# A change to a kernel

A Trainium2 kernel in raw Bass. Each change is traced through the code before it is run; then its result is given, and at the end why.

## The inputs

From the reference program:

~~~python
D_MODEL = 1024
BATCH = 1
SEQ = 512
DEPTH = 1
CHUNK = 64
N_META = 16
D_CONV = D_MODEL // 4
CONV_WIDTH = 31
N_Q_HEADS = 8
N_KV_HEADS = 2
HEAD_DIM = 64
D_ATTN = N_Q_HEADS * HEAD_DIM
D_KV = N_KV_HEADS * HEAD_DIM
WINDOW = 128
N_PREV_CHUNKS = WINDOW // CHUNK - 1
N_HGRN_HEADS = 4
HGRN_DIM = 64
D_HGRN = N_HGRN_HEADS * HGRN_DIM
D_MIX = D_CONV + D_ATTN + D_HGRN
IN_SPLITS = (2 * D_CONV, D_ATTN, D_KV, D_KV, D_HGRN, D_HGRN, D_HGRN, D_HGRN)
D_IN_PROJ = 2 * D_CONV + D_ATTN + 2 * D_KV + 4 * D_HGRN
N_GROUPS = 4
EXPERTS_PER_GROUP = 8
N_EXPERTS = N_GROUPS * EXPERTS_PER_GROUP
TOP_K = 2
D_EXPERT = D_MODEL // 4
EPS = 1e-6
kernel_name = "hymba_chunked_conv_swa_hgrn2_hmoe"
_drawn_inputs = setup_inputs
def setup_inputs(seed: int = 0) -> dict:
    key = jax.random.key(seed)
    ks = jax.random.split(key, 24)
    def n(k, shape, scale):
        return scale * jax.random.normal(k, shape, jnp.float32)
    return {
        "x": n(ks[0], (BATCH, SEQ, D_MODEL), 1.0),
        "meta_tokens": n(ks[1], (N_META, D_MODEL), 1.0),
        "mix_norm": 1.0 + n(ks[2], (DEPTH, D_MODEL), 0.02),
        "w_in": n(ks[3], (DEPTH, D_MODEL, D_IN_PROJ), D_MODEL ** -0.5),
        "conv_dw_w": n(ks[4], (DEPTH, CONV_WIDTH, D_CONV), CONV_WIDTH ** -0.5),
        "conv_dw_b": n(ks[5], (DEPTH, D_CONV), 0.02),
        "conv_ln_g": 1.0 + n(ks[6], (DEPTH, D_CONV), 0.02),
        "conv_ln_b": n(ks[7], (DEPTH, D_CONV), 0.02),
        "attn_sinks": n(ks[8], (DEPTH, N_Q_HEADS), 0.5),
        "hgrn_lb_logits": n(ks[9], (DEPTH, D_HGRN), 0.5),
        "hgrn_norm_g": 1.0 + n(ks[10], (DEPTH, D_HGRN), 0.02),
        "w_out": n(ks[11], (DEPTH, D_MIX, D_MODEL), D_MIX ** -0.5),
        "ffn_norm": 1.0 + n(ks[12], (DEPTH, D_MODEL), 0.02),
        "w_router_group": n(ks[13], (DEPTH, D_MODEL, N_GROUPS), D_MODEL ** -0.5),
        "b_router_group": n(ks[14], (DEPTH, N_GROUPS), 0.01),
        "w_router_expert": n(ks[15], (DEPTH, D_MODEL, N_EXPERTS), D_MODEL ** -0.5),
        "b_router_expert": n(ks[16], (DEPTH, N_EXPERTS), 0.01),
        "w_exp_gate": n(ks[17], (DEPTH, N_EXPERTS, D_MODEL, D_EXPERT), D_MODEL ** -0.5),
        "w_exp_up": n(ks[18], (DEPTH, N_EXPERTS, D_MODEL, D_EXPERT), D_MODEL ** -0.5),
        "w_exp_down": n(ks[19], (DEPTH, N_EXPERTS, D_EXPERT, D_MODEL), D_EXPERT ** -0.5),
        "final_norm": 1.0 + n(ks[20], (D_MODEL,), 0.02),
    }
def setup_inputs(seed=0):
    import zlib
    import numpy as np
    out = dict(_drawn_inputs(seed))
    spreads = {}
    factors = {'conv_ln_g': 9.369,
     'conv_ln_b': 3.949,
     'attn_sinks': 15.319,
     'hgrn_norm_g': 11.845,
     'b_router_group': 11.442,
     'b_router_expert': 12.745,
     'final_norm': 8.67,
     'ffn_norm': 2.673}
    for name, (base, spread) in spreads.items():
        noise = np.random.default_rng([zlib.crc32(name.encode()), seed]).standard_normal(out[name].shape)
        drawn = base * np.exp(spread * noise) if base else spread * noise
        out[name] = __import__('jax').numpy.asarray(drawn.astype(out[name].dtype))
    for name, factor in factors.items():
        out[name] = (out[name] * factor).astype(out[name].dtype)
    return out
~~~

## The kernel

This version passes the check below. Parts that the changes do not touch are left out, as marked.

~~~python
import numpy as np
import concourse.bass as bass
from concourse import mybir
from collections import namedtuple
from contextlib import ExitStack
F32 = mybir.dt.float32
I32 = mybir.dt.int32
U32 = mybir.dt.uint32
ALU = mybir.AluOpType
ACT = mybir.ActivationFunctionType
AX = mybir.AxisListType.X
P = 128
D = 1024
KT = D // P
SEQ = 512
NT = SEQ // P
META = 16
# ... lines 18 to 20 left out
HD = 64
NQ, NKV = 8, 2
NE, NG, EPG = 32, 4, 8
# ... lines 24 to 40 left out
ET = NT - 1
# ... lines 42 to 103 left out
K_ID = 0
# ... lines 105 to 111 left out
K_MASK = K_RESET + SEQ
# ... lines 113 to 119 left out
K_DEAD = K_MASK
# ... lines 121 to 125 left out
EDGE = META + 2 * P
# ... lines 127 to 161 left out
def trunk(nc, x, w_in, attn_sinks, w_out, ffn_norm, w_router_group, b_router_group, w_router_expert,
          b_router_expert, final_norm, w_exp, turned, params, table, normed, expert_out, resid, out):
    ctx = ExitStack()
    with ctx:
        def sb(name, shape, dt=F32, of=ctx):
            return of.enter_context(nc.sbuf_tensor(name, shape, dt))
        def sem(name):
            return ctx.enter_context(nc.semaphore(name))
        bank_pair = [ctx.enter_context(nc.psum_tensor(f"bank_pair{i}", [P, 1024], F32)) for i in range(4)]
        bank = [bank_pair[i // 2][:, i % 2 * 512:(i % 2 + 1) * 512] for i in range(8)]
# ... lines 172 to 174 left out
        cst = sb("cst", [P, K_ALL])
# ... lines 176 to 179 left out
        gathered = sb("gathered", [P, D])[:, :]
# ... lines 181 to 183 left out
        area_m = sb("area_m", [P, KT * SEQ])
        area_g = sb("area_g", [P, KT * D_IN])
        at = [0]
        def cut(area, n, shape=None):
            a = area[:, at[0]:at[0] + n]
            at[0] += n
            return a
# ... lines 191 to 193 left out
        xr = [kept[:, j * D:(j + 1) * D] for j in range(NT - 1)] + [xs[:, NT - 1, :]]
        hT = area_h[:, :].rearrange("p (k t) -> p k t", k=KT)
        mixT = area_m[:, :].rearrange("p (k t) -> p k t", k=KT)
        TT = META + SEQ
        raw = area_x[:, :].rearrange("p (k t) -> p k t", k=KT)
        warm = area_m[:, 0:3 * P]
        root = area_m[:, 2 * SEQ + 2 * TT:2 * SEQ + 3 * TT]
# ... lines 201 to 209 left out
        early_sums = area_g[:, at[0]:at[0] + 3 * PARTS]
        late_from = at[0] + 3 * PARTS
# ... lines 212 to 220 left out
        assert at[0] >= late_from
# ... lines 222 to 225 left out
        at[0] = KT * D_IN - (4 * SEQ + 2 * NT * KW + NT * P + P + KT)
        assert at[0] >= 7 * PIECE
# ... lines 228 to 233 left out
        vp = cut(area_g, NT * P).rearrange("p (j e) -> p j e", j=NT)
        vm = cut(area_g, P)
# ... lines 236 to 243 stand in the diff
        hgrn_cols = [w_in_sb[:, k, C_HQ:C_HQ + 1024] for k in range(3, 7)]
        k2 = hgrn_cols[0].rearrange("p (c i e) -> p c i e", c=NC_, i=2)
# ... lines 246 to 249 left out
        at[0] = 7 * KT * DE
# ... lines 251 to 257 left out
        assert at[0] <= KT * D_IN
        sig = area_m[:, 2 * SEQ:2 * SEQ + 2 * TT].rearrange("p (c t) -> p c t", c=2)
        ed = [area_m[:, 2 * SEQ:4 * SEQ].rearrange("p (c t) -> p c t", c=2),
              area_m[:, 4 * SEQ:6 * SEQ].rearrange("p (c t) -> p c t", c=2)]
# ... lines 262 to 270 left out
        ident = cst[:, K_ID:K_ID + P]
        eps = cst[:, K_EPS:K_EPS + 1]
        one = cst[:, K_ONE:K_ONE + 1]
        ss, rstd = stat[:, 0:5], stat[:, 5:10]
        d_cst, d_rest, d_par, d_sink = sem("d_cst"), sem("d_rest"), sem("d_par"), sem("d_sink")
        d_x = [sem(f"d_x{j}") for j in range(NT)]
        d_win = [sem(f"d_win{i}") for i in range(7)]
# ... lines 278 to 285 stand in the diff
        b_ready = sem("b_ready"); lev_d = sem("lev_d"); lev_e = sem("lev_e"); lev_w = sem("lev_w")
        kb_ready = sem("kb_ready"); kbT = sem("kbT"); k2_a = sem("k2_a")
        u_done = sem("u_done"); state_done = sem("state_done"); g_done = sem("g_done"); g_used = sem("g_used")
        o_done = sem("o_done"); o_taken = sem("o_taken"); osq_done = sem("osq_done"); ms_done = sem("ms_done"); orstd = sem("orstd"); y_h = sem("y_h")
        conv_done = sem("conv_done"); conv_means = sem("conv_means"); cen_done = sem("cen_done")
        conv_factor = sem("conv_factor"); cnorm = sem("cnorm"); y_c = sem("y_c")
        s_done = sem("s_done"); s_ready = sem("s_ready"); p_exp = sem("p_exp"); p_ready = sem("p_ready")
        pT = sem("pT"); pa_ready = sem("pa_ready"); pb_ready = sem("pb_ready"); pv = sem("pv"); y_a = sem("y_a")
        sums_ready = sem("sums_ready"); part_made = sem("part_made")
        first_copied = sem("first_copied"); parts_added = sem("parts_added"); first_out = sem("first_out")
# ... lines 296 to 302 left out
        xf = area_h[:, 0:NT * D].rearrange("p (j d) -> p j d", j=NT)
        xg = [xf[:, 2, :], gathered]
        x_picked = xg[0]
        assert PIECE == 2 * D and XS == 2
        xT = [area_m[:, i * KT * P:(i + 1) * KT * P].rearrange("p (k c) -> p k c", k=KT) for i in range(2)]
        yb = [area_m[:, 2 * KT * P + i * D:2 * KT * P + (i + 1) * D] for i in range(2)]
        sg, ab, aT = (cst[:, K_MEAN + i * P:K_MEAN + (i + 1) * P] for i in range(3))
        ye = [a[:, 0:NT * D].rearrange("p (j d) -> p j d", j=NT) for a in (slot_of[5], slot_of[4])]
        at[0] = 0
        NR = NG + NE
        late = area_m[:, 3 * D:4 * D]
# ... lines 314 to 318 left out
        assert at[0] <= D and 2 * NT * P == D
        early_slot = area_m[:, 0:2 * ET * ROWS_A].rearrange("p (i c) -> p i c", i=2 * ET)
        assert 2 * ET * ROWS_A <= ET * P
        at[0] = SEQ
        early_val, early_of = (cut(area_m, 2 * ET * SLOTS).rearrange("p (k j n) -> p k j n", k=2, j=ET) for _ in range(2))
        at[0] = 0
# ... lines 325 to 327 left out
        at[0] = 10
        gm, m1, m2, gsum, wd = (cut(stat, NT) for _ in range(5))
        gexp = cut(stat, NT * NG).rearrange("p (j n) -> p j n", j=NT)
        at[0] = K_DEAD + KT * NR + 4 * P
        logit = cut(cst, NT * NR).rearrange("p (j n) -> p j n", j=NT)
        t4, oh4 = (cut(cst, NT * NG).rearrange("p (j n) -> p j n", j=NT) for _ in range(2))
# ... lines 334 to 336 left out
        assert at[0] <= K_IOTA
        rank, sum3, sum3_late = ev, t32[:, 0, :], t32[:, 1, :]
        at[0] = K_RESET + P
# ... lines 340 to 342 left out
        assert at[0] <= K_MASK
        at[0] = NT * D
        falling, code, code_last, cap = (cut(area_h, NE) for _ in range(4))
        assert at[0] <= KT * (META + SEQ)
        at[0] = K_DEAD
# ... lines 348 to 363 left out
        assert at[0] <= K_DEAD + KT * NR + 4 * P
        mix_flat = cut(cst, NT * P)
        mix = mix_flat.rearrange("p (j c) -> p j c", j=NT)
# ... lines 367 to 373 stand in the diff
        d_xg = [sem(f"d_xg{i}") for i in range(XS)]; d_sc = [sem(f"d_sc{i}") for i in range(2)]
        xT_made = sem("xT_made"); xT_lo = sem("xT_lo"); xT_hi = sem("xT_hi")
        gu_done = sem("gu_done"); sg_ready = sem("sg_ready"); act_ready = sem("act_ready")
        aT_made = sem("aT_made"); aT_ready = sem("aT_ready"); dn_done = sem("dn_done"); y_lo = sem("y_lo"); y_hi = sem("y_hi")
        nstep = sem("nstep"); diag_ready = sem("diag_ready"); first_sum = sem("first_sum")
        d_fill = sem("d_fill"); mix_made = sem("mix_made"); mix_turned = sem("mix_turned"); mix_ready = sem("mix_ready"); mixed = sem("mixed")
        picked_rows = sem("picked_rows"); rows_picked = sem("rows_picked")
        m_free = sem("m_free"); m_w = sem("m_w"); m_col = sem("m_col"); m_xg = sem("m_xg")
        m_xT = sem("m_xT"); m_xTr = sem("m_xTr"); m_gu = sem("m_gu"); m_sg = sem("m_sg"); m_act = sem("m_act")
        m_aT = sem("m_aT"); m_aTr = sem("m_aTr"); m_down = sem("m_down"); m_ylo = sem("m_ylo"); m_yhi = sem("m_yhi"); m_sc = sem("m_sc")
        summed = sem("summed"); ostat = sem("ostat"); o_ready = sem("o_ready"); d_out = sem("d_out")
        passed = sem("passed")
# ... lines 386 to 437 left out
        def mixer_sync(sp):
# ... lines 439 to 463 left out
            sp.dma_start(xr[ET], x[0, ET * P:, :]).then_inc(d_resid, 16)
# ... lines 465 to 481 left out
            sp.wait_ge(wr_ready, 1)
# ... lines 483 to 489 left out
            sp.dma_start(resid[ET * P:, :], xr[ET]).then_inc(d_spill, 16)
# ... lines 491 to 496 left out
        def mixer_scalar(act):
            an = [0]
            def step(ins):
                an[0] += 1
                ins.then_inc(a_step, 1)
                act.wait_ge(a_step, an[0])
# ... lines 503 to 505 left out
            for k in range(KT):
# ... lines 507 to 513 stand in the diff
            act.preload_act_table_set("sigmoid_and_others")
            def keys_out(half):
                for g in range(2):
                    for to in range(2):
                        dst, s = slice(to * HD, to * HD + HD), slice(g * HD, g * HD + HD)
                        src = half_of("k", half)[s, META * (1 - half):].rearrange("p (j t) -> p j t", j=2)
                        if half == 0:
                            meta_k = half_of("k", 0)[s, 0:META].unsqueeze(1).to_broadcast([HD, NT, META])
# ... lines 522 to 527 left out
            def first_copy(n):
                act.wait_ge(part_made, part_count(n, P1))
                nc.scalar.activation(head_of(n, 1), part_bank(n, "A")[:, lead_of(n):EDGE], ACT.Copy,
                                     scale=HD ** -0.5 if n[0] == "q" else 1.0).then_inc(first_copied, 1)
            def first_tile(n, func):
                act.wait_ge(part_made, part_count(n, P2))
                nc.scalar.activation(head_of(n, 0), part_bank(n, "A")[:, lead_of(n):EDGE], func,
                                     scale=HD ** -0.5 if n[0] == "q" else 1.0).then_inc(first_out, 1)
# ... lines 536 to 539 left out
            for i in range(2):
                act.wait_ge(hT_v, KT + 5 + 2 * (i + 1))
# ... lines 542 to 564 left out
            def values_out(i):
# ... lines 566 to 569 left out
                if i + 1 < NT:
                    nc.scalar.activation(vp[0:HD, i + 1, :], src[HD:P, 0:P], ACT.Copy).then_inc(a_step, 1); an[0] += 1
# ... lines 572 to 597 left out
            for j in range(1, NT):
                nc.scalar.activation(vp[HD:HD + META, j, :], src[0:META, 0:P], ACT.Copy).then_inc(a_step, 1); an[0] += 1
            nc.scalar.activation(vm[0:META, :], src[0:META, 0:P], ACT.Copy).then_inc(a_step, 1); an[0] += 1
            for ti in range(2):
                s = src[32 * ti + 32:32 * ti + 32 + META, :]
                nc.scalar.activation(v2m[0:META, ti, :], s[:, 0:HD], ACT.Copy).then_inc(a_step, 1); an[0] += 1
                last = nc.scalar.activation(v2m[HD:HD + META, ti, :], s[:, HD:P], ACT.Copy)
# ... lines 605 to 609 left out
            def keys_turned(half):
                for ti in range(2):
                    src = bank[5 + ti][half * HD:half * HD + HD, :].rearrange("p (r h e) -> p r h e", r=4, h=2)
                    for hp in range(2):
                        nc.scalar.activation(k2[hp * HD:hp * HD + HD, half::2, ti, :], src[:, :, hp, :], ACT.Copy).then_inc(k2_a, 1)
# ... lines 615 to 619 left out
            for hp in range(2):
                nc.scalar.activation(k2m[hp * HD:hp * HD + META, :, :], src[:, :, hp, :], ACT.Copy).then_inc(k2_a, 1)
# ... lines 622 to 625 left out
            nc.scalar.activation(osq, mixT[:, 0:2, :], ACT.Square).then_inc(conv_factor, 1)
# ... lines 627 to 631 left out
            for i in range(2):
                nc.scalar.activation(mixT[:, i, :], mixT[:, i, :], ACT.Silu, scale=cols[:, 72 + i:73 + i],
# ... lines 634 to 636 left out
            nc.scalar.activation(mixT[:, 6:8, :], mixT[:, 6:8, :], ACT.Silu).then_inc(y_c, 1)
            act.preload_act_table_set("natural_log_exp_and_others")
            def head_squares(ti):
                if ti == 0:
                    act.wait_ge(o_done, 1)
                    nc.scalar.activation(qf[:, ti, :], bank[7][:, :], ACT.Square).then_inc(osq_done, 1)
                    nc.scalar.activation(o_sb[:, ti, :], bank[7][:, :], ACT.Copy).then_inc(o_taken, 1)
                else:
# ... lines 645 to 651 stand in the diff
            def probs(u):
                act.wait_ge(s_ready, u + 1)
                i = u % 3
                for h in range(4):
                    lo = HD if u < 2 else 0
                    nc.scalar.activation(sc[i][:, h, lo:], sc[i][:, h, lo:], ACT.Exp, bias=mx[i][:, h:h + 1],
                                         accum_out=rs[i][:, h:h + 1]).then_inc(a_step, 1); an[0] += 1
                nc.scalar.activation(es[i], es[i], ACT.Exp).then_inc(p_exp, 1)
            def tile_a(u):
# ... lines 661 to 663 left out
                lo = META if u < 2 else HD + META
# ... lines 665 to 669 left out
            def heads_out(u):
# ... lines 671 to 673 left out
                    act.wait_ge(cnorm, 2)
                src = bank[4][:, 0:256].rearrange("p (i t) -> p i t", i=2)
# ... lines 676 to 682 stand in the diff
                act.wait_ge(xfT, 2 * j + 2)
                src = bank[TURN_BANK[j, 1]][:, :].rearrange("p (k t) -> p k t", k=4)
                nc.scalar.activation(mixT[:, 4:8, j * P:(j + 1) * P], src, ACT.Copy).then_inc(hfT_a, 1)
# ... lines 686 to 713 left out
            def weights():
                act.wait_ge(wdiff, 1)
                nc.scalar.activation(gexp, gexp, ACT.Exp).then_inc(wexp, 1)
                act.wait_ge(wdiff, 2)
                nc.scalar.activation(wd, wd, ACT.Exp).then_inc(wexp, 1)
                act.preload_act_table_set("silu_and_others")
            return weights
        def mixer_vector(dve):
            vn = [0]
            def step(ins):
                vn[0] += 1
                ins.then_inc(v_step, 1)
                dve.wait_ge(v_step, vn[0])
            def mark(ins):
                vn[0] += 1
# ... lines 729 to 737 stand in the diff
                    w = w_in_sb[:, k, C_GATE:C_GATE + 256]
                    V.tensor_scalar(w, w, cols[:, 62 + k:63 + k], None, ALU.mult).then_inc(gate_w, 1)
            def square_added(k):
                dve.wait_ge(squared, k + 1)
                if k >= 2:
                    dve.wait_ge(sq_added, k - 1)
                V.tensor_tensor(hT[:, 0, :], hT[:, 0, :], hT[:, k, :], ALU.add).then_inc(sq_added, 1)
# ... lines 745 to 764 left out
            def add_part(n, o):
# ... lines 766 to 776 left out
                if n[0] == "q":
                    V.scalar_tensor_tensor(out=dst, in0=part, scalar=HD ** -0.5, in1=other, op0=ALU.mult, op1=ALU.add).then_inc(parts_added, 1)
# ... lines 779 to 807 left out
            dve.wait_ge(root_ready, 1)
            for k in range(KT):
                V.scalar_tensor_tensor(out=hT[:, k, :], in0=raw[:, k, :], scalar=cols[:, 62 + k:63 + k], in1=root,
                                       op0=ALU.mult, op1=ALU.mult).then_inc(hT_v, 1)
            dve.wait_ge(product, made("gate1"))
            dve.wait_ge(hT_v, KT)
            lo, hi = slice(0, KH), slice(KH, KT)
            V.tensor_tensor(tw1, hT[:, lo, EDGE:], hT[:, lo, META:EDGE], ALU.subtract).then_inc(hT_v, 1)
            V.tensor_copy(tw2[:, :, 0:META], hT[:, lo, 0:META]).then_inc(hT_v, 1)
            dve.wait_ge(hT_v, KT + 1)
            V.tensor_tensor(tw2[:, :, META:], hT[:, hi, EDGE:], tw1, ALU.subtract).then_inc(hT_v, 1)
            V.tensor_tensor(tw3, hT[:, hi, EDGE:], hT[:, lo, EDGE:], ALU.subtract).then_inc(hT_v, 1)
            dve.wait_ge(hT_v, KT + 3)
            V.tensor_tensor(tw4, hT[:, hi, 0:EDGE], tw2, ALU.subtract).then_inc(hT_v, 1)
            for i in range(2):
                for h in range(2):
                    V.tensor_tensor(sig[:, i, half_cols(h)], half_of(f"gate{i}", h), root[:, half_cols(h)], ALU.mult).then_inc(hT_v, 1)
# ... lines 825 to 869 left out
            V.tensor_tensor(ed[0].rearrange("p i (c t) -> p i c t", t=CHUNK),
                            bc[:, :, :, CHUNK - 1:CHUNK].to_broadcast([P, 2, NC_, CHUNK]), bc, ALU.subtract).then_inc(lev_d, 1)
# ... lines 872 to 912 left out
            V.tensor_tensor(osq[:, 0, :], mixT[:, 0, :], mixT[:, 1, :], ALU.add).then_inc(conv_done, 1)
# ... lines 914 to 966 left out
            def hgrn_out(ti):
# ... lines 968 to 970 left out
                V.scalar_tensor_tensor(out=mixT[:, 6 + ti, :], in0=o_sb[:, ti, :], scalar=cols[:, 76 + ti:77 + ti],
                                       in1=mixT[:, 6 + ti, :], op0=ALU.mult, op1=ALU.mult).then_inc(y_h, 1)
            add_part("q1", C22)
            for n in range(2 * (nl + 1)):
# ... lines 975 to 979 left out
                if l == nl:
                    g, a = (v.rearrange("p (c t) -> p c t", t=CHUNK) for v in (bank[2 + n % 2][:, :], A[:, ti, :]))
                    V.tensor_tensor(a, g, m.unsqueeze(1).to_broadcast([P, NC_, CHUNK]), ALU.mult).then_inc(g_used, 1)
# ... lines 983 to 988 left out
                if n == MEANS_AT:
                    dve.wait_ge(conv_means, 1)
                    for i in range(2):
                        V.tensor_tensor(mixT[:, i, :], mixT[:, i, :], bank[7][:, :], ALU.subtract).then_inc(cen_done, 1)
# ... lines 993 to 997 left out
                if n == NORM_AT:
                    dve.wait_ge(conv_factor, 3)
                    for i in range(2):
                        V.tensor_tensor(mixT[:, i, :], mixT[:, i, :], ed[0][:, 0, :], ALU.mult).then_inc(cnorm, 1)
# ... lines 1002 to 1012 left out
            def normed_rows(j):
# ... lines 1014 to 1016 left out
                dve.wait_ge(fstat, j + 1)
                V.scalar_tensor_tensor(out=xf[:, j, :], in0=xr[j], scalar=rstd[:, j:j + 1], in1=gain,
                                       op0=ALU.mult, op1=ALU.mult).then_inc(xf_ready, 1)
            def router_half(j, n=0):
# ... lines 1021 to 1023 left out
                V.tensor_copy(dst, src).then_inc(hfT_v, 1)
# ... lines 1025 to 1031 left out
            def select(js, logits_in, n_logits):
                dve.wait_ge(logits, n_logits)
                for j in js:
                    dve.wait_ge(fstat, j + 1)
# ... lines 1036 to 1088 left out
            def early_rows():
# ... lines 1090 to 1098 left out
                V.tensor_tensor(early_slot, cst[:, K_IOTA:K_IOTA + ROWS_A].unsqueeze(1).to_broadcast(by_row),
                                early_row.rearrange("p k j -> p (k j)").unsqueeze(2).to_broadcast(by_row), ALU.is_equal).then_inc(match, 1)
# ... lines 1101 to 1104 left out
            def early_known():
                mark(V.tensor_tensor(rank[:, 0:ET, :], rank_early, code.unsqueeze(1).to_broadcast([P, ET, NE]), ALU.add))
# ... lines 1107 to 1115 left out
            for u in range(U):
# ... lines 1117 to 1128 left out
                else:
# ... lines 1130 to 1133 left out
                    if u + 2 < U:
                        biased(u + 2)
# ... lines 1136 to 1142 stand in the diff
                    router_half(0)
                if u >= 5 and u % 2 == 1:
                    normed_rows((u - 5) // 2)
# ... lines 1146 to 1153 stand in the diff
            dve.wait_ge(v_step, vn[0])
            step(V.tensor_tensor(sum3, both[:, 0, :], both[:, 1, :], ALU.add))
            mark(V.tensor_tensor(early_val, picked[:, :, 0:ET, 0:SLOTS],
                                 tok2[:, :, 0:ET].unsqueeze(3).to_broadcast([P, 2, ET, SLOTS]), ALU.mult))
# ... lines 1158 to 1169 left out
            V.tensor_tensor(gexp, logit[:, :, 0:NG], gm.unsqueeze(2).to_broadcast([P, NT, NG]), ALU.subtract).then_inc(wdiff, 1)
            V.tensor_tensor(wd, m2, m1, ALU.subtract).then_inc(wdiff, 1)
# ... lines 1172 to 1178 left out
            def sort_in():
# ... lines 1180 to 1197 left out
                V.tensor_tensor(rest_is.rearrange("p (e r) -> p e r", e=len(REST[0])),
                                cst[:, K_IOTA + 1:K_IOTA + 1 + ROWS_B].unsqueeze(1).to_broadcast(by_rest),
                                rest_rank.unsqueeze(2).to_broadcast(by_rest), ALU.is_equal).then_inc(rest_in, 1)
# ... lines 1201 to 1233 left out
            def places():
# ... lines 1235 to 1265 left out
                for k in range(2):
                    for j in range(0, NT, 2):
                        V.tensor_tensor(slot_is[:, k, j:j + 2, :], cst[:, K_IOTA:K_IOTA + P].unsqueeze(1).to_broadcast([P, 2, P]),
                                        row_f[:, k, j:j + 2].unsqueeze(2).to_broadcast([P, 2, P]), ALU.is_equal).then_inc(match, 1)
# ... lines 1270 to 1276 left out
            def spare_in():
                step(V.tensor_tensor(diag[0:NE, :], incl[0:NE, :], ident[0:NE, 0:NE], ALU.mult))
                step(V.tensor_reduce(incl_col[0:NE, :], diag[0:NE, :], AX, ALU.add))
                V.tensor_scalar(upto[0:NE, :], cst[0:NE, K_IOTA:K_IOTA + NE], incl_col[0:NE, :], None, ALU.is_ge).then_inc(order_in, 1)
            def spares():
# ... lines 1282 to 1284 left out
                dve.wait_ge(wexp, 1)
                step(V.tensor_reduce(gsum, gexp, AX, ALU.add))
                dve.wait_ge(wexp, 2)
# ... lines 1288 to 1304 left out
                dve.wait_ge(mix_turned, 2 + h)
                V.tensor_copy(gain_out[:, h * 512:(h + 1) * 512], bank[7][:, :]).then_inc(mix_ready, 1)
# ... lines 1307 to 1318 stand in the diff
                        ins = T.matmul(half_of(n, h), w_in_sb[:, k, COL[n]:COL[n] + P], raw[:, k, half_cols(h)],
                                       start=(k == 0), stop=(k == KT - 1))
                    if k == KT - 1:
                        ins.then_inc(product, 1)
                if k == KT - 3:
                    pe.wait_ge(d_cst, 16)
# ... lines 1325 to 1331 stand in the diff
                for h, t in enumerate((slice(0, cut_of("k")), slice(cut_of("k"), TT))):
                    ins = T.matmul(half_of("k", h), w_in_sb[:, k, C_K:C_K + P], hT[:, k, t], start=(k == 0), stop=(k == KT - 1))
            ins.then_inc(product, 1)
            def fast_part(n, o):
# ... lines 1336 to 1340 left out
                if o == P1:
                    pe.wait_ge(d_win[LOAD_OF["q" if n[0] == "q" else n]], 16)
                    w, h, out_b = w_lo[:, :, one], h_lo[:, :, first:EDGE], acc[0][:, first:EDGE]
                elif o == P6:
                    pe.wait_ge(hT_v, KT + 3)
                    pe.wait_ge(sums_ready, 4 * f + 4)
                    w, h, out_b = w_parts[f][:, 1], tw2[:, :, first:EDGE], acc[1][:, first:EDGE]
                elif o == P5:
                    if f == 0:
                        pe.wait_ge(evac, taken("k"))
                    w, h, out_b = w_parts[f][:, 0], tw1, acc[2][:, META:EDGE]
                elif o == P2:
                    pe.wait_ge(first_copied, f + 1)
                    w, h, out_b = w_hi[:, :, one], h_hi[:, :, first:EDGE], acc[0][:, first:EDGE]
                elif o == P7:
                    pe.wait_ge(hT_v, KT + 5)
                    pe.wait_ge(parts_added, added_count(n, U2))
                    w, h, out_b = w_lo[:, :, two], tw3, acc[1][:, META:EDGE]
                elif o == P3:
                    pe.wait_ge(parts_added, added_count(n, S15))
                    w, h, out_b = w_parts[f][:, 2], h_hi[:, :, EDGE:], acc[2][:, META:EDGE]
                else:
                    pe.wait_ge(parts_added, added_count(n, C22))
                    w, h, out_b = w_hi[:, :, two], tw4[:, :, first:EDGE], acc[1][:, first:EDGE]
                for k in range(KH):
                    ins = T.matmul(out_b, w[:, k, :], h[:, k, :], start=(k == 0 and o in (P1, P6, P5)), stop=(k == KH - 1),
# ... lines 1367 to 1494 left out
            def hgrn_means(ti):
                pe.wait_ge(osq_done, ti + 1)
                pe.wait_ge(o_taken, ti + 1)
                T.matmul(bank[7][:, :], cst[:, K_HEAD:K_HEAD + P], qf[:, ti, :], start=True, stop=True).then_inc(ms_done, 1)
            def turn(u):
# ... lines 1500 to 1505 left out
                for h in range(4):
                    T.transpose(bank[5][0:HD + META - lo, h * P:(h + 1) * P], sc[i][:, h, lo:HD + META], ident)
                    ins = T.transpose(bank[6][:, h * P:(h + 1) * P], sc[i][:, h, HD + META:], ident)
                ins.then_inc(pT, 1)
            def values(u):
# ... lines 1511 to 1515 left out
                e = slice(g * HD, g * HD + HD)
                pa_of, pb_of = (a.rearrange("p (r h t) -> p h r t", r=2, h=2) for a in (pa, pb))
                outs = [bank[4][h * HD:h * HD + HD, 0:2 * P].rearrange("p (r t) -> p r t", r=2) for h in range(2)]
                for h, o in enumerate(outs):
                    if p == 0:
                        T.matmul(o, vm[0:META, e], pa_of[0:META, h], start=True, stop=False)
                    else:
                        T.matmul(o, vp[0:HD + META, p, e], pa_of[0:HD + META, h], start=True, stop=False)
# ... lines 1524 to 1526 left out
            def project(i, ks=range(KT)):
                j, n = i // 2, i % 2
                if i == 0:
                    pe.wait_ge(y_c, 2)
                    pe.wait_ge(orstd, 3)
                if n == 0:
                    pe.wait_ge(y_a, 2 * j + 2)
                if j == 0:
                    pe.wait_ge(d_wout[n], 16)
                if i >= 1:
                    pe.wait_ge(h2_done, i)
                for k in ks:
                    if i == 0 and k == 6:
                        pe.wait_ge(y_h, 2)
                    ins = T.matmul(bank[7][:, :], mixT[:, k, j * P:(j + 1) * P], w_out_sb[:, n, k, :],
                                   start=(k == 0), stop=(k == KT - 1))
                if k == KT - 1:
                    ins.then_inc(oproj, 1)
            def router_turn(j, n):
                pe.wait_ge(h2_done, 2 * j + n + 1)
                for k in range(4):
# ... lines 1548 to 1558 stand in the diff
            pe.wait_ge(first_out, FAST.index("q1"))
            pe.wait_ge(parts_added, added_count("q1", C21))
# ... lines 1561 to 1563 left out
            for u in range(U):
# ... lines 1565 to 1572 left out
                elif u >= 2:
                    project(u - 2)
# ... lines 1575 to 1578 left out
                    router_turn(j, 1)
                values(u)
# ... lines 1581 to 1590 stand in the diff
                T.matmul(o[:, 0:3 * NE], tri, both[:, 0:3, :], start=True, stop=False)
                T.matmul(o[:, NE:3 * NE], ones, both[:, 0:2, :], start=False, stop=False)
                T.matmul(o[:, 2 * NE:3 * NE], ones, both[:, 0, :], start=False, stop=True).then_inc(ranks, 1)
            def early_lists():
                pe.wait_ge(match, 1)
                vals = early_val.rearrange("p k j n -> p (k j) n")
                for i in range(2 * ET):
                    for n in range(2):
                        T.matmul(bank[2][n * ROWS_A:(n + 1) * ROWS_A, 0:EARLY], early_slot[:, i, :], vals[:, i, n::2],
# ... lines 1600 to 1611 stand in the diff
            early_lists()
            project(7, range(3, KT))
            pe.wait_ge(hfT_v, 4)
            router(3, bank[6], range(4))
# ... lines 1616 to 1618 left out
            pe.wait_ge(hfT_v, 5)
            router(3, bank[6], range(4, KT)).then_inc(logits, 1)
        def mixer_gpsimd(pool):
            Q = nc.gpsimd
            Q.dma_start(sink[:, :], attn_sinks.to_broadcast([P, NQ])).then_inc(d_sink, 16)
            pool.wait_ge(product, 1)
            Q.dma_start(rbias[:, 0:NG], b_router_group[0:1, :].to_broadcast([P, NG])).then_inc(d_rt, 16)
# ... lines 1626 to 1632 stand in the diff
                pool.wait_ge(xf_ready, j + 1)
                Q.dma_start(normed[j * P:(j + 1) * P, :], xf[:, j, :]).then_inc(d_norm, 16)
# ... lines 1635 to 1642 left out
        def turn_x(T, src):
            cols_of = src.rearrange("p (d k) -> p k d", k=KT)
            for k in range(KT):
                ins = T.transpose(bank[2 + k // 4][:, (k % 4) * P:(k % 4 + 1) * P], cols_of[:, k, :], ident)
            return ins
        def gate_up(T, out_b, x, slot, ks):
            for k in ks:
                for h in range(2):
                    ins = T.matmul(out_b[h * BC:(h + 1) * BC, 0:2 * P], x[:, k, :],
                                   w_gate_up[slot][:, :, k, h * P:(h + 1) * P], start=(k == 0), stop=(k == KT - 1))
            return ins
        def gate_up_small(T, out_b, x, slot, ks):
            for k in ks:
                for q in range(4):
                    ins = T.matmul(out_b[q * 32:(q + 1) * 32, 0:P], x[:, k, :],
# ... lines 1658 to 1660 left out
        def turn_act(T):
            return T.transpose(bank[4][:, 0:P], ab, ident)
        def turn_act_small(T):
            return T.transpose(bank[4][:, 0:BC], ab[BC:P, :], ident[BC:P, BC:P])
        def down(T, out_b, slot):
            for f in range(2):
                for n in range(2):
                    ins = T.matmul(out_b[n * BC:(n + 1) * BC, :], aT[:, f * BC:(f + 1) * BC],
                                   w_down[slot][:, f, n * 512:(n + 1) * 512], start=(f == 0), stop=(f == 1))
            return ins
        def down_small(T, out_b, slot):
            for f in range(2):
                for n in range(4):
                    ins = T.matmul(out_b[n * 32:(n + 1) * 32, 0:256], aT[:, f * 32:(f + 1) * 32],
# ... lines 1675 to 1691 left out
        def rows_back(queue, with_resid):
            for j in BACK:
                if with_resid and j == ET:
                    queue.dma_start(xr[j], resid[j * P:(j + 1) * P, :]).then_inc(d_spill, 16)
# ... lines 1696 to 1741 left out
        def experts_scalar(act, weights):
# ... lines 1743 to 1813 left out
            def row_stats(j, s, src):
                A_.activation(area_w[:, JUNK:JUNK + D], src, ACT.Square, accum_out=ss[:, j:j + 1]).then_inc(nstep, 1)
                act.wait_ge(nstep, s + 2 * j + 1)
                A_.activation(rstd[:, j:j + 1], ss[:, j:j + 1], ACT.Ln, bias=eps, scale=1.0 / D).then_inc(nstep, 1)
# ... lines 1818 to 1839 left out
        def experts_vector(dve, sort_in, order, experts, words, places, index, spare_in, spares, last_rows, last_rows_turned, gain_taken):
# ... lines 1841 to 1867 left out
            def row_weights():
                dve.wait_ge(gu_done, ROOM_FROM)
                for k in range(2):
                    V.tensor_scalar(weight_of[:, k, :], ident, w_rest[:, k, ET:ET + 1], None, ALU.mult).then_inc(diag_ready, 1)
# ... lines 1872 to 1945 left out
            with dve.If(more > 0):
                V.tensor_copy(xr[ET], total).then_inc(summed, 1)
# ... lines 1948 to 2136 left out
        def experts_gpsimd(pool):
            Q = nc.gpsimd
# ... lines 2139 to 2141 left out
            def rows_in(i):
# ... lines 2143 to 2146 left out
                Q.indirect_dma_start(xg[buffer_of(i)], None, normed[0:n, :], index_of(i, idx_eg, idx_g),
                                     bounds_check=n - 1, oob_is_err=False).then_inc(d_xg[buffer_of(i)], 16)
            def rows_out(i):
                pool.wait_ge(y_lo, END_OF[i] + 1)
                pool.wait_ge(y_hi, END_OF[i] + 1)
                Q.indirect_dma_start(expert_out, index_of(i, idx_es, idx_s),
                                     yb[i % 2], None, bounds_check=2 * SEQ - 1, oob_is_err=False).then_inc(d_sc[i % 2], 16)
            def column(dst, idx, m, steps):
                Q.tensor_copy(dst, idx[0:BC, bass.ds(m + COLUMNS, 1)]).then_inc(m_col, 1)
# ... lines 2156 to 2158 left out
            pool.wait_ge(routed, 1)
            early_in, late_in = ([i for i in GATHERED if KIND[i] == k] for k in ("early", "late"))
# ... lines 2161 to 2167 stand in the diff
            pool.wait_ge(d_norm, 16 * NT)
            pool.wait_ge(routed, 2)
# ... lines 2170 to 2172 left out
            for i in range(2, LAST):
# ... lines 2174 to 2176 left out
                if i == GAIN_AFTER:
                    pool.wait_ge(mix_made, NT)
                    Q.dma_start(gain_out[0:1, :], final_norm.rearrange("(a d) -> a d", a=1)).then_inc(d_gain, 16)
# ... lines 2180 to 2186 left out
            with pool.If(more > 0):
                with pool.Fori(0, more) as m:
# ... lines 2189 to 2191 left out
                    Q.indirect_dma_start(xg[0][0:BC, :], None, normed,
# ... lines 2193 to 2198 left out
                    Q.indirect_dma_start(expert_out, bass.IndirectOffsetOnAxis(ap=col_s.bitcast(U32), axis=0),
# ... lines 2200 to 2259 left out
~~~

## The check

Each version is built for the chip and then run in the instruction-level simulator with its race detector on. The run must end, and the outputs must be finite and agree with the reference within bounds. A version can fail by a data race, a semaphore race, a deadlock, NaN or inf, wrong values, a read of memory that it has not written, or a refusal by the build. The simulator fills memory that was never written with NaN and refuses most reads of bytes that still belong to an earlier tile.

## Change 1, to the kernel above

~~~diff
--- before.py
+++ after.py
@@ -236,8 +236,11 @@
         at[0] += KT
         ffn_gain = cols[:, 78:78 + KT]
         va = cst[:, K_RESET:K_RESET + NT * P].rearrange("p (j e) -> p j e", j=NT)
+        wr = gathered[:, 0:KT * HD].rearrange("p (k n) -> p k n", k=KT)
+        by_half = gathered[:, KT * HD:KT * HD + ET * P]
         at[0] = K_DEAD
-        wr = cut(cst, KT * (NG + NE)).rearrange("p (k n) -> p k n", k=KT)
+        fold = cut(cst, NG + NE)
+        at[0] = K_DEAD + KT * (NG + NE)
         h_low = cut(cst, 4 * P).rearrange("p (k t) -> p k t", k=4)
         gain = area_h[:, 3 * D:4 * D]
         gain_out = gain
@@ -278,8 +281,8 @@
         d_wout = [sem("d_wout0"), sem("d_wout1")]
         d_resid = sem("d_resid")
         d_gate = [sem(f"d_gate{i}") for i in range(3)]
-        warm_ready = sem("warm_ready"); gate_w = sem("gate_w"); squared = sem("squared"); sq_added = sem("sq_added")
-        ss_done = sem("ss_done"); root_ready = sem("root_ready"); hT_v = sem("hT_v")
+        gate_w = sem("gate_w"); squared = sem("squared"); sq_added = sem("sq_added")
+        root_ready = sem("root_ready"); hT_v = sem("hT_v")
         product = sem("product"); evac = sem("evac"); glu_done = sem("glu_done")
         a_step = sem("a_step"); v_step = sem("v_step")
         kf_steps = sem("kf_steps"); gates = sem("gates")
@@ -367,7 +370,7 @@
         assert at[0] <= K_IOTA
         oproj = sem("oproj"); h2_done = sem("h2_done"); fstat = sem("fstat"); xf_ready = sem("xf_ready")
         d_norm = sem("d_norm"); xfT = sem("xfT"); hfT_a = sem("hfT_a"); hfT_v = sem("hfT_v"); d_rt = sem("d_rt"); d_gain = sem("d_gain")
-        logits = sem("logits"); wdiff = sem("wdiff"); wexp = sem("wexp")
+        logits = sem("logits"); by_half_made = sem("by_half_made"); by_half_out = sem("by_half_out"); wdiff = sem("wdiff"); wexp = sem("wexp")
         wr_ready = sem("wr_ready"); counts = sem("counts"); order_in = sem("order_in"); ordered = sem("ordered")
         tables = sem("tables"); picks = sem("picks"); ranks = sem("ranks"); match = sem("match"); slots = sem("slots"); routed = sem("routed"); rest_in = sem("rest_in")
         d_gu = [sem(f"d_gu{i}") for i in range(RING)]; d_dn = [sem(f"d_dn{i}") for i in range(RING)]; d_spill = sem("d_spill")
@@ -507,7 +510,7 @@
                 act.wait_ge(d_x[k // 2], 16)
                 nc.scalar.activation(hT[:, k, :], raw[:, k, :], ACT.Square).then_inc(squared, 1)
             act.wait_ge(d_cst, 16)
-            act.wait_ge(ss_done, 1)
+            act.wait_ge(ms_done, 1)
             for h in range(2):
                 step(nc.scalar.activation(root[:, half_cols(h)], bank[4 + h][:, 0:HALF], ACT.Ln, bias=eps, scale=1.0 / D))
             nc.scalar.activation(root, root, ACT.Exp, scale=-0.5).then_inc(root_ready, 1)
@@ -645,7 +648,7 @@
                     act.wait_ge(o_taken, ti + 1)
                     nc.scalar.activation(qf[:, ti, :], o_sb[:, ti, :], ACT.Square).then_inc(osq_done, 1)
             def head_factor(ti):
-                act.wait_ge(ms_done, ti + 1)
+                act.wait_ge(ms_done, ti + 2)
                 nc.scalar.activation(o_factor[:, ti, :], bank[7][:, :], ACT.Ln, bias=eps).then_inc(orstd, 1)
                 act.wait_ge(orstd, 2 * ti + 1)
                 nc.scalar.activation(o_factor[:, ti, :], o_factor[:, ti, :], ACT.Exp, scale=-0.5).then_inc(orstd, 1)
@@ -676,7 +679,7 @@
                 nc.scalar.activation(mixT[:, 2 + 2 * g:4 + 2 * g, p * P:(p + 1) * P], src, ACT.Copy).then_inc(y_a, 1)
             def second_norm(j):
                 act.wait_ge(h2_done, 2 * j + 2)
-                step(nc.scalar.activation(xf[:, j, :] if j < ET else gathered, xr[j], ACT.Square, accum_out=ss[:, j:j + 1]))
+                step(nc.scalar.activation(xf[:, j, :] if j < ET else area_m[:, 2 * SEQ:4 * SEQ], xr[j], ACT.Square, accum_out=ss[:, j:j + 1]))
                 step(nc.scalar.activation(rstd[:, j:j + 1], ss[:, j:j + 1], ACT.Ln, bias=eps, scale=1.0 / D))
                 nc.scalar.activation(rstd[:, j:j + 1], rstd[:, j:j + 1], ACT.Exp, scale=-0.5).then_inc(fstat, 1)
             def router_half(j):
@@ -729,9 +732,10 @@
                 ins.then_inc(v_step, 1)
                 return vn[0]
             V = nc.vector
-            V.memset(warm, 0.0).then_inc(warm_ready, 1)
+            V.memset(warm, 0.0).then_inc(gate_w, 1)
             mark(V.memset(glu[:, :, 0:TAPS - 1], 0.0))
             mark(V.memset(vp[:, :, :], 0.0))
+            mark(V.memset(wr[:, :, NG + NE:], 0.0))
             def gate_weights(i):
                 dve.wait_ge(d_gate[i], 16)
                 for k in range(GATE_KS[i].start, GATE_KS[i].stop):
@@ -1136,7 +1140,8 @@
                     tile_b(u)
                 if u == 3:
                     dve.wait_ge(d_rt, 64)
-                    V.tensor_tensor(wr, wr, ffn_gain.unsqueeze(2).to_broadcast([P, KT, NR]), ALU.mult).then_inc(wr_ready, 1)
+                    step(V.tensor_tensor(fold, ident[:, 0:NR], ident[:, HD:HD + NR], ALU.add))
+                    V.tensor_tensor(wr[:, :, 0:NR], wr[:, :, 0:NR], ffn_gain.unsqueeze(2).to_broadcast([P, KT, NR]), ALU.mult).then_inc(wr_ready, 1)
                     mark(V.tensor_scalar(falling, cst[:, K_IOTA:K_IOTA + NE], -1.0, float(NE), ALU.mult, ALU.add))
                     build_codes()
                 if u == U - 1:
@@ -1146,8 +1151,13 @@
             residual(5)
             router_half(1)
             router_half(2)
+            def halves_out(j0, j1):
+                dve.wait_ge(by_half_made, j1 - 1)
+                V.tensor_copy(by_half[:, j0 * P:j1 * P], bank[j1 - 1][:, j0 * P:j1 * P]).then_inc(by_half_out, 1)
+            halves_out(0, 2)
             for k in range(2):
                 mark(V.tensor_scalar(tok2[:, k], cst[:, K_TOK:K_TOK + NT], float(k * SEQ - FAR), None, ALU.add))
+            halves_out(2, 3)
             normed_rows(2)
             select(range(ET), bank[0], ET)
             dve.wait_ge(picks, ET)
@@ -1307,12 +1317,12 @@
             return sort_in, order, experts, words, places, index, spare_in, spares, last_rows, last_rows_turned, gain_taken
         def mixer_tensor(pe):
             T = nc.tensor
-            pe.wait_ge(warm_ready, 1)
+            pe.wait_ge(gate_w, 1)
             for _ in range(3):
                 T.matmul(bank[7][:, 0:2 * P], warm[:, 0:P], warm[:, P:3 * P], start=True, stop=True)
             for k in range(KT):
                 pe.wait_ge(d_x[k // 2], 16)
-                pe.wait_ge(gate_w, k + 1)
+                pe.wait_ge(gate_w, k + 2)
                 for i in range(2):
                     n = f"gate{i}"
                     for h in range(2):
@@ -1325,7 +1335,7 @@
                     pe.wait_ge(sq_added, KT - 1)
                     for h in range(2):
                         ins = T.matmul(bank[4 + h][:, 0:HALF], cst[:, K_ONE:K_ONE + P], hT[:, 0, half_cols(h)], start=True, stop=True)
-                    ins.then_inc(ss_done, 1)
+                    ins.then_inc(ms_done, 1)
             pe.wait_ge(d_win[LOAD_OF["k"]], 16)
             for k in range(KT):
                 pe.wait_ge(hT_v, k + 1)
@@ -1548,11 +1558,9 @@
                     ins = T.transpose(bank[TURN_BANK[j, n]][:, k * P:(k + 1) * P], xr[j][:, (4 * n + k) * P:(4 * n + k + 1) * P], ident)
                 ins.then_inc(xfT, 1)
             def router(j, out_b, ks):
-                if j == 0:
-                    pe.wait_ge(wr_ready, 1)
                 for k in ks:
-                    src = h_low[:, k, :] if j == NT - 1 and k < 4 else mixT[:, k, j * P:(j + 1) * P]
-                    ins = T.matmul(out_b[:, j * NR:(j + 1) * NR], src, wr[:, k, :], start=(k == 0), stop=(k == KT - 1))
+                    src = h_low[:, k, :] if k < 4 else mixT[:, k, j * P:(j + 1) * P]
+                    ins = T.matmul(out_b[:, j * NR:(j + 1) * NR], src, wr[:, k, 0:NR], start=(k == 0), stop=(k == KT - 1))
                 return ins
             hgrn_output(0, range(NC_ // 2))
             pe.wait_ge(g_used, 2 * (nl + 1))
@@ -1581,10 +1589,18 @@
                 if u == 1:
                     scores(4)
                     hgrn_means(1)
-            def router_of(j):
-                pe.wait_ge(hfT_a, j + 1)
-                pe.wait_ge(hfT_v, j + 1)
-                router(j, bank[0], range(KT)).then_inc(logits, 1)
+            def router_halves(j0, j1):
+                pe.wait_ge(wr_ready, 1)
+                pe.wait_ge(hfT_a, j1)
+                pe.wait_ge(hfT_v, j1)
+                for k in range(KT):
+                    h = k % 2
+                    ins = T.matmul(bank[j1 - 1][h * HD:(h + 1) * HD, j0 * P:j1 * P], wr[:, k, :], mixT[:, k, j0 * P:j1 * P],
+                                   start=k < 2, stop=k >= KT - 2)
+                ins.then_inc(by_half_made, 1)
+            def router_fold(j):
+                pe.wait_ge(by_half_out, max(j, 1))
+                T.matmul(bank[0][:, j * NR:(j + 1) * NR], by_half[:, j * P:(j + 1) * P], fold, start=True, stop=True).then_inc(logits, 1)
             def early_ranks():
                 pe.wait_ge(picks, ET)
                 o = bank[1]
@@ -1600,12 +1616,15 @@
                                  start=(i == 0), stop=(i == 2 * ET - 1))
                 T.matmul(bank[2][:, EARLY:EARLY + SLOTS], ones, sum3[:, 0:SLOTS], start=True, stop=True).then_inc(slots, 1)
             tri, ones = cst[:, K_TRI:K_TRI + P], cst[:, K_ONE:K_ONE + P]
-            router_of(0)
             router_turn(2, 0)
             router_turn(2, 1)
-            router_of(1)
-            router_of(2)
-            project(6)
+            router_halves(0, 2)
+            router_halves(2, 3)
+            router_fold(0)
+            router_fold(1)
+            project(6, range(2))
+            router_fold(2)
+            project(6, range(2, KT))
             early_ranks()
             router_turn(3, 0)
             project(7, range(3))
@@ -1626,7 +1645,7 @@
             Q.dma_start(rbias[:, NG:], b_router_expert[0:1, :].to_broadcast([P, NE])).then_inc(d_rt, 16)
             pool.wait_ge(g_used, 2 * (len(LEVELS) + 1))
             Q.dma_start(wr[:, :, 0:NG], w_router_group[0].rearrange("(k p) n -> p k n", p=P)).then_inc(d_rt, 16)
-            Q.dma_start(wr[:, :, NG:], w_router_expert[0].rearrange("(k p) n -> p k n", p=P)).then_inc(d_rt, 16)
+            Q.dma_start(wr[:, :, NG:NG + NE], w_router_expert[0].rearrange("(k p) n -> p k n", p=P)).then_inc(d_rt, 16)
             pool.wait_ge(part_made, part_count("q1", P4))
             Q.dma_start(gain, ffn_norm[0:1, :].to_broadcast([P, D])).then_inc(d_gain, 16)
             for j in range(ET):
@@ -2161,7 +2180,7 @@
             rows_in(early_in[0])
             pool.wait_ge(xf_ready, NT)
             Q.dma_start(normed[ET * P:, :], xf[:, ET, :]).then_inc(d_norm, 16)
-            pool.wait_ge(fstat, NT)
+            pool.wait_ge(logits, NT)
             rows_in(early_in[1])
             pool.wait_ge(d_fill, 32)
             rows_out(0)
~~~

### Trace

1. Hunks in order.
 - Layout: `wr` becomes `gathered[:, 0:512]` viewed [P, 8, 64]; `by_half` is `gathered[:, 512:896]`; `fold` takes 36 columns at `K_DEAD`; `h_low` stays at `K_DEAD + 288`.
 - Semaphores: `warm_ready` and `ss_done` go; `by_half_made` and `by_half_out` come.
 - Scalar: root waits on `ms_done` 1; `head_factor` waits `ti + 2`; the j=3 square's junk output moves from `gathered` to `area_m[:, 1024:2048]`.
 - Vector: the warm memset increments `gate_w`; the pad memset of `wr` is a new mark; `fold` is built; `wr` is scaled on 36 columns; `halves_out` is added twice.
 - Tensor: `gate_w` waits shift by one; the sum of squares increments `ms_done`; `router_of` becomes `router_halves` (banks 1, 2) and `router_fold` (bank 0); project(6) is split.
 - Pool: the expert DMA ends at `NG + NE`; `rows_in(early_in[1])` waits on `logits` 4 instead of `fstat` 4.

2. `gate_w`. The increments come from Vector alone: warm memset (1), then eight weight scalings (2..9). Tensor waits 1 before the warm matmuls, then `k + 2`: 2 for k=0, 5 for k=3, 9 for k=7. The Trainium skill's PSUM page states that the Vector queue is strict FIFO, so no later scaling can stand in for the memset. The counts match.

3. `ms_done`. Tensor raises it to 1 after the sum of squares, then `hgrn_means(0)` to 2 and `hgrn_means(1)` to 3. Scalar waits 1, 2, 3. All increments are attached to matmuls of one engine that complete in program order. No wait can be met by the wrong increment.

4. Are the pad columns ever written? `wr[:, :, NG + NE:]` covers 36:64 of all eight blocks and is cleared at the start. The DMAs fill 0:4 and 4:36, and `dve.wait_ge(d_rt, 64)` covers all four DMAs on that semaphore. `step(fold)` then waits `v_step` up to `vn[0]`, which includes the pad's mark. The scaling that follows increments `wr_ready`, and `router_halves` begins with `pe.wait_ge(wr_ready, 1)`. So fold, pads and scaled columns all precede the first Tensor read. The pad mark comes after the two existing start marks, so any wait for values 1 or 2 keeps its meaning; later values come from `vn`.

5. `fold` lands where the mask was. Is the mask still read? The `wr` DMA starts after `pool.wait_ge(g_used, 2 * (len(LEVELS) + 1))`, and Vector writes fold only after those DMAs land. The mask operations on Vector that increment `g_used` are finished by then. The later overlay at `K_DEAD` formerly had to respect `wr` until router(3); fold's last reader, `router_fold(2)`, stands earlier on Tensor.

6. Arithmetic of `router_halves(0, 2)`. For k=0, `wr[:, 0, :]` is [128, 64] and the moving operand `mixT[:, 0, 0:256]` is [128, 256]; the output is `bank[1][0:64, 0:256]`. k=1 goes to partitions 64:128. `start=k < 2` gives each half its own first matmul; `stop` falls at k=6 and k=7. The PSUM page of the Trainium skill puts clearing per bank and 32-partition quadrant, so k=1's clear touches quadrants 2 and 3 only and leaves the even sum alone. 256 fp32 columns fit in a bank.
 The second call covers `bank[2][:, 256:384]`.

7. Arithmetic of the fold. `fold[p, n] = ident[p, n] + ident[p, 64 + n]`, so row n and row 64+n each have a one in column n, for n below 36. `by_half[:, j*128:(j+1)*128]` as stationary gives tokens on the output partitions, and the product adds even-k and odd-k sums. Pad rows 36:64 and 100:128 are finite zeros times zeros. Output columns are `j*36:(j+1)*36`, the layout that `select(range(ET), bank[0], ET)` expects. Correct values.

8. Handshakes. `halves_out(0, 2)` waits `by_half_made` 1; `halves_out(2, 3)` waits 2. `router_fold` waits 1, 1, 2. `logits` rises to 3, then 4 at router(3). Vector reaches `halves_out` after `router_half(2)`, which needs `router_turn(2, 0)`; Tensor issues both turns before the halves. `router_turn(2, 1)` needs `h2_done` 6, given by `residual(5)` ahead of it on Vector. project(6) waits 6 as well. No cycle appears in the printed lines.

9. Banks 1 and 2 afterwards. `early_ranks` writes bank 1 after `picks`, raised by select, which follows both copies on Vector. `early_lists` writes bank 2 after `match`, later still. During `halves_out(0, 2)` Tensor writes bank 2 or waits, never bank 1. Bank 0 is written by folds while nothing printed reads it until `logits` 3. project(6)'s split group lives in bank 7, so a fold's clear in bank 0 cannot touch it.

10. Banks 1 and 2 beforehand. `router_halves(0, 2)` waits for both halves of tiles 0 and 1; the second call waits for tile 2 as well. That covers evacuated turns of those tiles. The removed `router_of(0)` also held `router_turn(2, 0)` behind `hfT_a` 1 and `hfT_v` 1. Could the turn now overwrite a bank of tile 0 still being read? That needs `TURN_BANK[2, n]` to equal a tile-0 bank, or bank 1 for the new write. The definition of `TURN_BANK` is left out, so this stays an exposure, not a finding.

11. Contents of `mixT` under the new order. `early_slot` (0:384 of `area_m`) and `early_val` (from 512) overlie tiles 0..2 of blocks 0 and 1, read by the halves. Vector writes them after select, hence after `logits` 3, which follows every halves matmul. project(6) and project(7) read tile 3, columns 384:512 and 896:1024 there. `early_slot` ends by 384; with at most 32 slots `early_val` and `early_of` end by 896. Disjoint.

12. New junk target `area_m[:, 1024:2048]`: blocks 2 and 3 of mixT, also `xT[1]`. `second_norm(3)` waits `h2_done` 8, so project(7) and the halves before it have finished. router(3) reads `h_low` for k below 4 and blocks 4..7 from column 2048 on. For `xT[1]` later, Scalar waits on its own step, and Vector's work on tile 3 waits `fstat` 4 before expert work. Closed as far as printed.

13. `gathered` as `xg[1]`. The old guard `fstat` 4 protected it from the junk square, which no longer goes there. Its Tensor readers before the gather are now the halves and router(3) through `wr` and the folds through `by_half`; `logits` 4 is attached to router(3)'s last matmul, after all of them. `early_in[0]` is issued earlier without that guard, as before for the same buffer danger; `routed` precedes it, and buffer 0 is `xf[:, 2, :]`.

14. Weighing: semaphore merges, fold algebra and lifetimes all close. The riskiest new access is the write of `bank[1]` together with the earlier tile-2 turns; `pe.wait_ge(hfT_a, j1)` and `pe.wait_ge(hfT_v, j1)` close tiles 0 and 1, and only the unseen bank table leaves a possible race. The forecast is a pass, with a data race as the likeliest alternative.

Verdict before the run: it passes the check (chance of passing: 73 in 100).

### Result

The version produced NaN or inf.

~~~text
NonfiniteError: bank_pair1 has 4992 nan elements, 7.6171875%
~~~

## Trying a fix

The message reports 4992 NaN in `bank_pair1`, banks 2 and 3, where `turn_x` puts the turned rows. 7.6171875% is 4992 of 128 × 512, one bank. `rows_in` gathers with `oob_is_err=False`, so out-of-range rows likely keep what `gathered` held. Before, the j=3 square filled all 1024 columns. The change moved that output to `area_m`; `wr` and `by_half` fill only 0:896, leaving 896:1024 unwritten. `cols_of` sends column 8d + k to partition d, so the gap feeds partitions 112 to 127: 16 × 4 blocks × 78 skipped rows makes 4992. A repair can write the tail finitely before the gather. Returning the square to `gathered` would destroy `wr` before router(3), so a memset beside the pad's suits.

~~~diff
--- before.py
+++ after.py
@@ -737,4 +737,5 @@
             mark(V.memset(vp[:, :, :], 0.0))
             mark(V.memset(wr[:, :, NG + NE:], 0.0))
+            mark(V.memset(gathered[:, KT * HD + ET * P:], 0.0))
             def gate_weights(i):
                 dve.wait_ge(d_gate[i], 16)
~~~

Every column of `gathered` is now finite before the first gather into it. The fold `step` waits for the new mark, and `wr_ready`, the halves and `logits` 4 carry that order to Pool. Stale finite rows should be harmless, as the old squares were. The risk is a left-out line that counts on a literal `v_step` value or uses the tail early; the matching arithmetic makes a pass likely. Chance of passing: 88 in 100.

The patched version passed the check.

The run confirms that filling columns 896:1024 removes the NaN; it was not run on a chip. This cures the fault: every row has finite contents before the gather. The count of 78 skipped rows is worked back from the message, since the index lines are left out; that such rows keep their old contents fits both runs. "would destroy `wr`" is too strong: no printed line orders the square against router(3), so it could. Nothing of the change is given up, and no second place shows.

## Why change 1 failed

A gather that may skip rows need not fill its whole buffer: a skipped row shows whatever was there before. The rule comes from `oob_is_err=False` in the code and the check's stated NaN fill. Before the change, the square in `second_norm(3)` wrote all of `gathered`, and `fstat` 4 ordered it before the gather.

On a chip those columns hold old bytes, perhaps harmless.

The trace in hindsight. Step 13 went wrong. It treated `gathered` only as a buffer whose readers must finish, and took the old guard on `fstat` 4 as protection against the junk square alone. It never asked whether a gather fills every row.

Step 12 likewise examined only the new target, `area_m[:, 2 * SEQ:4 * SEQ]`, and not what the old target lost. The printed widths, `KT * HD` and `ET * P`, and `oob_is_err=False` in `rows_in` were enough to raise the question. For buffer 0, `normed_rows(2)` fills `xf[:, 2, :]`, which is why only `gathered` was exposed.

Step 14's claim that "lifetimes all close" was false for the same reason: the first contents of `gathered` had not been traced. It ranked a data race over the unseen bank table as the likeliest failure. No run reported one, and the patched version keeps those lines.

To carry over. When a change redirects a throw-away write, check whether that write also initialised its old buffer, above all where a gather with `oob_is_err=False` may leave rows untouched and a full-width transpose reads them.
